# A change to a kernel

A Trainium2 kernel in raw Bass. Each change is traced through the code before it is run; then its result is given, and at the end why.

## The inputs

From the reference program:

~~~python
D_MODEL = 1024
BATCH = 1
SEQ = 2048
DEPTH = 1
M_HEADS = 4
M_DH = D_MODEL // 8
M_W = M_HEADS * M_DH
M_CHUNK = 64
CONV_K = 4
F_HEADS = 8
F_DH = D_MODEL // 16
F_W = F_HEADS * F_DH
Q_BLOCK = 128
D_MIX = M_W + F_W
EPS = 1e-6
SPLITS = (M_W, M_W, M_W, M_W, M_W, M_HEADS, M_HEADS,
          F_W, F_W, F_W, F_W, F_HEADS)
SPLIT_IDX = [int(s) for s in np.cumsum(SPLITS)[:-1]]
D_IN = int(sum(SPLITS))
kernel_name = "hymba_mlstm_fox_adaln_layer"
_drawn_inputs = setup_inputs
def setup_inputs(seed: int = 0) -> dict:
    key = jax.random.key(seed)
    ks = jax.random.split(key, 16)
    f32 = jnp.float32
    x = jax.random.normal(ks[0], (BATCH, SEQ, D_MODEL), f32)
    c = jax.random.normal(ks[1], (BATCH, D_MODEL), f32)
    norm_g = 1.0 + 0.02 * jax.random.normal(ks[2], (DEPTH, D_MODEL), f32)
    w_ada = 0.5 * D_MODEL ** -0.5 * jax.random.normal(ks[3], (DEPTH, D_MODEL, 3 * D_MODEL), f32)
    b_ada = 0.02 * jax.random.normal(ks[4], (DEPTH, 3 * D_MODEL), f32)
    w_in = D_MODEL ** -0.5 * jax.random.normal(ks[5], (DEPTH, D_MODEL, D_IN), f32)
    conv_w = CONV_K ** -0.5 * jax.random.normal(ks[6], (DEPTH, CONV_K, 2 * M_W), f32)
    conv_b = 0.01 * jax.random.normal(ks[7], (DEPTH, 2 * M_W), f32)
    b_igate = 0.1 * jax.random.normal(ks[8], (DEPTH, M_HEADS), f32)
    b_fgate_m = (jnp.linspace(3.0, 6.0, M_HEADS, dtype=f32)[None, :]
                 + 0.1 * jax.random.normal(ks[9], (DEPTH, M_HEADS), f32))
    mlstm_norm_g = 1.0 + 0.02 * jax.random.normal(ks[10], (DEPTH, M_W), f32)
    b_fgate_f = (jnp.linspace(1.0, 5.0, F_HEADS, dtype=f32)[None, :]
                 + 0.1 * jax.random.normal(ks[11], (DEPTH, F_HEADS), f32))
    fox_qnorm_g = 1.0 + 0.02 * jax.random.normal(ks[12], (DEPTH, F_DH), f32)
    fox_knorm_g = 1.0 + 0.02 * jax.random.normal(ks[13], (DEPTH, F_DH), f32)
    w_out = D_MIX ** -0.5 * jax.random.normal(ks[14], (DEPTH, D_MIX, D_MODEL), f32)
    return {"x": x, "c": c, "norm_g": norm_g, "w_ada": w_ada, "b_ada": b_ada,
            "w_in": w_in, "conv_w": conv_w, "conv_b": conv_b, "b_igate": b_igate,
            "b_fgate_m": b_fgate_m, "mlstm_norm_g": mlstm_norm_g, "b_fgate_f": b_fgate_f,
            "fox_qnorm_g": fox_qnorm_g, "fox_knorm_g": fox_knorm_g, "w_out": w_out}
def setup_inputs(seed=0):
    import zlib
    import numpy as np
    out = dict(_drawn_inputs(seed))
    spreads = {}
    factors = {'norm_g': 6.396,
     'b_ada': 2.937,
     'conv_b': 64.0,
     'b_igate': 64.0,
     'mlstm_norm_g': 29.023,
     'fox_qnorm_g': 8.0,
     'fox_knorm_g': 8.0}
    for name, (base, spread) in spreads.items():
        noise = np.random.default_rng([zlib.crc32(name.encode()), seed]).standard_normal(out[name].shape)
        drawn = base * np.exp(spread * noise) if base else spread * noise
        out[name] = __import__('jax').numpy.asarray(drawn.astype(out[name].dtype))
    for name, factor in factors.items():
        out[name] = (out[name] * factor).astype(out[name].dtype)
    return out
~~~

## The kernel

This version passes the check below. Parts that the changes do not touch are left out, as marked.

~~~python
import math
from contextlib import ExitStack
import concourse.bass as bass
from concourse import mybir
F32 = mybir.dt.float32
F32R = mybir.dt.float32r
ALU = mybir.AluOpType
ACT = mybir.ActivationFunctionType
AX_X = mybir.AxisListType.X
P = 128
D_MODEL = 1024
SEQ = 2048
EPS = 1e-6
KT = D_MODEL // P
TT = SEQ // P
NB = 512
TB = SEQ // NB
M_HEADS, M_DH = 4, 128
F_HEADS, F_DH = 8, 64
M_W, F_W = M_HEADS * M_DH, F_HEADS * F_DH
CONV_K = 4
M_GATES = 5 * M_W
F_Q = M_GATES + 2 * M_HEADS
F_GATES = F_Q + 4 * F_W
D_IN = F_GATES + F_HEADS
M_TILES = 5 * M_W // P
F_TILES = 4 * F_W // P
U_TILES = M_TILES + F_TILES
HEADS_IN_TILE = P // F_DH
ADA_ROWS = (CONV_K + 1) * 2 * M_HEADS + 2 + M_HEADS
PARAM_ROWS = ADA_ROWS + 3 * KT
CHUNK = 128
CHUNKS = SEQ // CHUNK
A_FV, A_MV, A_MO, A_MQ, A_MK, A_MZ, A_FZ = (i * M_HEADS for i in range(7))
COL_G, COL_WS, COL_EM = range(3)
NORM_GAIN = (CONV_K + 1) * 2 * M_HEADS + 2
# ... lines 37 to 42 stand in the diff
def modulate_and_project(nc, block, a, scratch, keep, fox):
    with ExitStack() as ctx:
        def sb(name, shape, dt=F32):
            return ctx.enter_context(nc.sbuf_tensor("a_" + name, shape, dt))
        def sem(name):
            return ctx.enter_context(nc.semaphore("a_" + name))
        params, qk_gain = keep["params"], keep["qk_gain"]
        w_land, w_hi, w_lo = keep["w_in_land"], keep["w_in_hi"], keep["w_in_lo"]
        h_hi = sb("h_hi", [P, KT, SEQ], F32R)
        with nc.sbuf_tensor("a_ada_rows", [P, KT, SEQ], F32) as ada_land:
            pass
        h_lo = sb("h_lo", [P, KT, SEQ], F32R)
        ident = keep["ident"]
        head_mean = sb("head_mean", [P, P], F32R)
        par_rows = keep["modulated"][0:PARAM_ROWS, 0, 0:P]
        gate_bias = sb("gate_bias", [GATE_ROWS, 1])
# ... lines 59 to 61 left out
        with ExitStack() as late:
            def lsb(name, shape, dt=F32):
                return late.enter_context(nc.sbuf_tensor("a1_" + name, shape, dt))
# ... lines 65 to 86 left out
            unused = [squares[:, :, :], h_hi[:, KT - 2:, SEQ - NB:]]
# ... lines 88 to 126 left out
            HC = M_HEADS * CHUNKS
            assert F_HEADS * CHUNKS == P and CHUNK == P
            spare = work[:, :].rearrange("p (i c) -> p i c", c=CHUNK)
# ... lines 130 to 138 left out
            decay = lsb("decay", [M_HEADS, CHUNKS])
            to_turn = pre_low[0:HC]
# ... lines 141 to 170 left out
            G = M_HEADS
            LOADS = ((2, 3 * G - 2, F_Q + 2 * P), (3 * G, 2 * G, 2 * M_W), (5 * G, 2 * G, 0), (7 * G, G, 4 * M_W),
# ... lines 173 to 176 left out
            PARTS = [slice(0, (TB - 1) * NB), slice((TB - 1) * NB, SEQ)]
# ... lines 178 to 181 left out
            def _(sp):
# ... lines 183 to 210 left out
                for first, count, column in LOADS:
# ... lines 212 to 240 left out
                load_fox_z(sp, scratch, fox, 0, 0)
                sp.wait_ge(fox["z_landed"][0], 16)
            @block.gpsimd
            def _(pool):
# ... lines 245 to 274 left out
                pool.dma_start(scratch["gate_rows"], stage[0:GATE_ROWS, 0, :]).then_inc(stored, 16)
# ... lines 276 to 293 left out
                for kind, row, heads in ((FF, ROW_FF, F_HEADS), (F, ROW_F, M_HEADS), (I, ROW_I, M_HEADS)):
                    for buf, first in ((pre, row), (pre_low, row + ROW_LOW)):
                        pool.dma_start(buf[0:heads * CHUNKS, kind, :], scratch["gate_rows"][first:first + heads, :].rearrange(
                            "h (c t) -> (h c) t", t=CHUNK)).then_inc(rows_loaded, 16)
# ... lines 298 to 301 left out
                pool.dma_start(as_rows("f_end"), neg_sum[:, CHUNK - 1:]).then_inc(ends_stored, 16)
                pool.wait_ge(step["b_ready"], 1)
                pool.dma_start(as_rows("b_end"), b_sum[:, CHUNK - 1:]).then_inc(ends_stored, 16)
                pool.wait_ge(step["local_ready"], 1)
                pool.dma_start(as_rows("g_end"), g_local[:, CHUNK - 1:]).then_inc(ends_stored, 16)
# ... lines 307 to 313 left out
                pool.dma_start(scratch["m_prev"], m_next[:, 0:CHUNKS]).then_inc(carries_stored, 16)
# ... lines 315 to 317 left out
                pool.dma_start(m_col[:, :], as_rows("m_prev")).then_inc(carries_loaded, 16)
# ... lines 319 to 321 left out
                pool.dma_start(scratch["m_decay"], decay[:, :]).then_inc(gates_stored, 16)
                store_array(TURN + 7)
                pool.wait_ge(step["neg_all_ready"], 1)
                pool.dma_start(scratch["f_negF"].rearrange("h (c t) -> (h c) t", t=CHUNK), neg_all[:, :]
                               ).then_inc(gates_stored, 16)
                pool.wait_ge(step["g_max_ready"], 1)
                pool.dma_start(scratch["m_G"].rearrange("h (c t) -> (h c) t", t=CHUNK), g_max[:, :]).then_inc(gates_stored, 16)
                pool.wait_ge(step["exponentials"], 1)
                pool.dma_start(scratch["to_turn"], to_turn[:, :, :]).then_inc(gates_stored, 16)
# ... lines 331 to 337 left out
            def _(dve):
# ... lines 339 to 349 left out
                def inverse(i):
                    dve.wait_ge(rms_ready, i + 1)
                    dve.reciprocal(rstd[:, 2 * i:2 * i + 2], rms[:, 2 * i:2 * i + 2]).then_inc(rstd_ready, 1)
                def normalize(i):
                    inverse(i)
                    dve.wait_ge(rstd_ready, i + 1)
                    for t in range(2):
                        dve.tensor_scalar(x_pairs[i % RING][:, t], x_pairs[i % RING][:, t], rstd[:, 2 * i + t:2 * i + t + 1], None,
                                          ALU.mult).then_inc(x_scaled, 1)
# ... lines 359 to 368 left out
                inverse(0)
                inverse(1)
# ... lines 371 to 392 left out
                inverse(2)
                inverse(3)
# ... lines 395 to 402 left out
                for b in range(TB):
                    for k in range(KT):
                        split_h(b, k)
                        if 0 < b < TB - 1 and k in (2, 5):
                            normalize((b + 1) * G_PAIRS + (k == 5))
# ... lines 408 to 461 left out
                def gate_scans():
# ... lines 463 to 471 left out
                    dve.tensor_sub(to_turn[:, 0, :], pre[0:HC, I, :], b_sum[:, :]).then_inc(step["g_ready"], 1)
                    dve.wait_ge(step["g_ready"], 1)
                    dve.tensor_tensor_scan(out=g_local[:, :], data0=zeros[:, :], data1=to_turn[:, 0, :], initial=MASKED,
                                           op0=ALU.add, op1=ALU.max).then_inc(step["local_ready"], 1)
                def gate_carries():
# ... lines 477 to 482 left out
                    dve.tensor_max(decay[:, :], m_next[:, 0:CHUNKS], m_ends[:, 1, :]).then_inc(step["last_ready"], 1)
                    dve.wait_ge(step["last_ready"], 1)
                    dve.tensor_sub(decay[:, :], m_next[:, 0:CHUNKS], decay[:, :]).then_inc(step["decay_log"], 1)
                def gate_exponents():
# ... lines 487 to 491 left out
                    dve.tensor_add(to_turn[:, 2, :], b_sum[:, :], g_max[:, :]).then_inc(step["m_sum"], 1)
                    dve.tensor_scalar(to_turn[:, 1, :], to_turn[:, 0, :], g_max[:, CHUNK - 1:], None, ALU.subtract
                                      ).then_inc(step["exponents"], 1)
                    dve.wait_ge(step["m_sum"], 1)
                    dve.tensor_scalar(to_turn[:, 2, :], to_turn[:, 2, :], -1.0, EXP_MAX, ALU.mult, ALU.min
# ... lines 497 to 511 left out
                for kind, factor in ((0, 1.0), (1, float(M_DH) ** -0.5)):
                    with dve.Fori(0, G // 2) as n:
                        for par in range(2):
# ... lines 515 to 518 left out
                            for s in range(1, CONV_K):
                                dve.scalar_tensor_tensor(
                                    out=work[:, s:], in0=u_copy[:, par, 0:SEQ - s],
# ... lines 522 to 670 left out
            def _(act):
# ... lines 672 to 734 left out
                for j in range(TURN, TURN + 2 * G):
# ... lines 736 to 743 left out
                    if j == TURN + 5:
                        act.wait_ge(step["decay_log"], 1)
                        act.activation(decay[:, :], decay[:, :], ACT.Exp).then_inc(step["decay_ready"], 1)
                    if j == TURN + 7:
                        act.wait_ge(step["exponents"], 2)
                        act.activation(to_turn[:, 1:3, :], to_turn[:, 1:3, :], ACT.Exp).then_inc(step["exponentials"], 1)
# ... lines 750 to 769 left out
                with act.Fori(0, (END - SILU) // 2 - 1) as n:
                    for par in range(2):
                        sigmoid(par, n * 2 + par + SILU, 0, slice(0, SEQ))
                sigmoid(0, END - 2, 0, slice(0, SEQ))
# ... lines 774 to 776 left out
def load_fox_q(sp, scratch, fox, pair, J):
    sp.dma_start(fox["q"][J].bitcast(F32), scratch["qkT"][:, pair * P:(pair + 1) * P, J * NB:(J + 1) * NB].rearrange(
        "s p c -> p s c")).then_inc(fox["landed"][J], 16)
def load_fox_k(sp, scratch, fox, pair, c):
    rows = slice(F_W + pair * P, F_W + (pair + 1) * P)
    sp.dma_start(fox["k"][c].bitcast(F32), scratch["qkT"][:, rows, c * NB:(c + 1) * NB].rearrange(
        "s p c -> p s c")).then_inc(fox["landed"][c], 16)
def load_fox_neg_f(sp, scratch, fox, pair, c):
    sp.dma_start(fox["neg_f"][c], scratch["f_negF"][pair * HEADS_IN_TILE:(pair + 1) * HEADS_IN_TILE, c * NB:(c + 1) * NB]
                 .unsqueeze(0).broadcast_to([P, HEADS_IN_TILE, NB])).then_inc(fox["landed"][c], 16)
FOX_LANDED = 3 * 16
def load_fox_v(sp, scratch, fox, half, pair):
    cols = slice(half * SEQ // 2, (half + 1) * SEQ // 2)
    sp.dma_start(fox["v_tok"][:, :, :, :].rearrange("p t h d -> p (t h d)")[:, cols],
                 scratch["arrays"][(A_FV + pair) * P:(A_FV + pair + 1) * P, cols]).then_inc(fox["v_landed"][half], 16)
def fox_z(fox, pair, J):
    return fox["first_z"] if (pair, J) == (0, 0) else fox["gate_z"][:, J * NB:(J + 1) * NB]
def load_fox_z(sp, scratch, fox, pair, J):
    cols = slice(J * NB, (J + 1) * NB)
    sp.dma_start(fox_z(fox, pair, J), scratch["arrays"][(A_FZ + pair) * P:(A_FZ + pair + 1) * P, cols]
                 ).then_inc(fox["z_landed"][J == TB - 1], 16)
def forgetting_heads(nc, block, a, scratch, keep, fox, w_land):
    with ExitStack() as ctx:
        def sb(name, shape, dt=F32):
            return ctx.enter_context(nc.sbuf_tensor("f_" + name, shape, dt))
        def psum(name, shape):
            return ctx.enter_context(nc.psum_tensor("f_" + name, shape, F32))
        def sem(name):
            return ctx.enter_context(nc.semaphore("f_" + name))
        QT = NB // P
        GROUPS = TT // QT
        HP = HEADS_IN_TILE
        PAIRS = F_HEADS // HP
# ... lines 810 to 813 left out
        landed, v_landed, z_landed = fox["landed"], fox["v_landed"], fox["z_landed"]
        W_LAND = KT * D_MODEL
        BLOCK2 = (GROUPS - 1) * NB
        IN_W = W_LAND // BLOCK2
        REST = (HP * QT - IN_W) * BLOCK2
        after = fox["after"]
# ... lines 820 to 822 left out
        rests = [sb(f"probs_rest{i}", [P, REST]) for i in range(2)]
# ... lines 824 to 826 left out
        probs_t = [sb("probs_t", [P, HP, NB])[:, :, :], heads(keep["work"][:, HP * NB:2 * HP * NB])]
# ... lines 828 to 830 left out
        inv_sum = sb("inv_sum", [P, QT, HP])
        ident, mask = keep["ident"], keep["mask"]
        other = sb("probs_other", [P, W_LAND])
# ... lines 834 to 848 left out
        t_psum = sem("t_psum")
# ... lines 850 to 857 left out
        assert HP == 2 and GROUPS == 4 and IN_W * BLOCK2 <= W_LAND
# ... lines 859 to 865 left out
            width = (J + 1) * NB
            row = {0: h * QT + r, 1: h * QT + r, 2: h * QT + r, 3: (r - 2) * HP + h if r > 1 else h}[J]
            in_rest = J == 0 or (J == 2 and row >= IN_W) or (J == 3 and r == 1)
            first = (row - IN_W if J == 2 and in_rest else row) * width
            return (rests if in_rest else mains)[region][:, first + cols.start:first + cols.stop]
        def key_tiles(J):
            return QT * (J + 1)
        def columns_of(J, kt):
            return max(0, kt - QT * J) * P
        STEPS = [(n, J, kt) for n in range(PAIRS) for J in range(GROUPS) for kt in range(key_tiles(J))]
        CHUNKS_OF = [(n, J, r, c, NB if c < J else (r + 1) * P, c == J)
                     for n in range(PAIRS) for J in range(GROUPS) for r in range(QT) for c in range(J + 1)]
        PER_PAIR = len(STEPS) // PAIRS
# ... lines 879 to 885 stand in the diff
        def on_vector(use):
            kind, n, J, kt, h = use
            return kind == "inverse" or (h == 1 and (J == GROUPS - 1 or kt % 2 == 1))
        TAKEN = []
        for use in USES:
            TAKEN.append(sum(on_vector(x) == on_vector(use) for x in USES[:len(TAKEN) + 1]))
        def taken(eng, u):
            if u >= 0:
                eng.wait_ge(taken_by_dve if on_vector(USES[u]) else copied_by_act, TAKEN[u])
        def group_index(n, J):
            return n * GROUPS + J
        def step_index(n, J, kt):
# ... lines 898 to 905 left out
        def produced(s):
            if s >= POINTS[-1][0]:
                return POINTS[-1][1]
            (s0, c0), (s1, c1) = next(pair for pair in zip(POINTS, POINTS[1:]) if pair[0][0] <= s < pair[1][0])
# ... lines 910 to 916 left out
        for s in range(len(STEPS)):
            following = STEPS[s + 1][:2] if s + 1 < len(STEPS) and STEPS[s + 1][2] == 0 else None
            here = []
            while at < len(ROWS):
                m, row = ROWS[at]
                ready = m < produced(s - 1) and len(here) < 2 and sum(x[-1] for x in here) + row[-1] <= WIDEST
                if not (ready or (following is not None and row[:2] == following)):
                    break
                here.append(row)
                at += 1
            EXPS.append(here)
        assert at == len(ROWS) and produced(-1) == QT
        memory = fox["memory"]
# ... lines 930 to 939 stand in the diff
                if c == 3:
# ... lines 941 to 949 stand in the diff
                             y_out[:, J % 2, :]).then_inc(y_stored[J % 2], 16)
            def all_logits_of(n, J):
                sp.wait_ge(s_used, HP * (n * PER_PAIR + sum(QT * (i + 1) for i in range(J + 1))))
            for n in range(PAIRS):
                more = n + 1 < PAIRS
                for J in range(2):
                    store_y(n, J)
                    if (n, J) == (0, 0):
                        sp.wait_ge(z_landed[0], 3 * 16)
                    if more:
                        load_fox_z(sp, scratch, fox, n + 1, J)
                if more:
                    for J in range(3):
                        all_logits_of(n, J)
                        load_fox_q(sp, scratch, fox, n + 1, J)
                    all_logits_of(n, 3)
                    for c in range(GROUPS):
                        load_fox_k(sp, scratch, fox, n + 1, c)
# ... lines 968 to 973 stand in the diff
                    first_loads()
# ... lines 975 to 984 stand in the diff
                    load_fox_v(sp, scratch, fox, 0, n + 1)
                store_y(n, 3)
                if more:
                    load_fox_z(sp, scratch, fox, n + 1, 3)
                    sp.wait_ge(pv_done, step_index(n, 3, TT - 1) + 1)
                    load_fox_v(sp, scratch, fox, 1, n + 1)
            memory_rest(ALL_STORED)
        @block.gpsimd
        def _(pool):
            pool.wait_ge(fox["mask_ready"], 1)
            for n in range(PAIRS):
                for J in range(GROUPS):
                    pool.wait_ge(landed[J], (n + 1) * FOX_LANDED)
# ... lines 998 to 1011 left out
            pool.wait_ge(t_psum, USE_OF["inverse", PAIRS - 1, GROUPS - 1, None, None] + 1)
            memory["gpsimd"](pool)
        @block.tensor
        def _(pe):
            def scores(m):
                n, J, r, c, width, last = CHUNKS_OF[m]
                if r == 0 and c == 0:
                    pe.wait_ge(landed[J], (n + 1) * FOX_LANDED)
# ... lines 1020 to 1030 left out
            def turn(n, J, kt):
                for h in range(HP):
                    u = USE_OF["probs", n, J, kt, h]
# ... lines 1034 to 1039 left out
                    ins.then_inc(t_psum, 1)
                if kt == INV_AT:
                    u = USE_OF["inverse", n, J, None, None]
# ... lines 1043 to 1047 left out
                    ins.then_inc(t_psum, 1)
            def product(s, n, J, kt):
                for h in range(HP):
                    taken(pe, USE_OF["probs", n, J, kt, h])
                for half in range(2):
                    if kt == half * TT // 2 and J == kt // QT:
                        pe.wait_ge(v_landed[half], (n + 1) * 16)
# ... lines 1055 to 1063 left out
            def first_scores(chunks):
                if 0 in chunks:
                    pe.wait_ge(after["half_free"], U_TILES + 1)
                for m in chunks:
                    scores(m)
            memory_early, memory_rest = memory["tensor"](pe)
# ... lines 1070 to 1072 left out
            for s, step in enumerate(STEPS):
                more = s + 1 < len(STEPS)
                if s == EARLY_FROM:
# ... lines 1076 to 1078 left out
                for m in new:
                    scores(m)
                if more:
                    turn(*STEPS[s + 1])
                product(s, *step)
            pe.wait_ge(y_ready, PAIRS * GROUPS)
            memory_rest()
        @block.vector
        def _(dve):
# ... lines 1088 to 1105 left out
            def copies(s):
                n, J, kt = STEPS[s]
                for h in range(HP):
                    u = USE_OF["probs", n, J, kt, h]
                    if on_vector(USES[u]):
                        first = columns_of(J, kt)
                        dve.wait_ge(t_psum, u + 1)
# ... lines 1113 to 1122 left out
            def gate(n, J):
                u = USE_OF["inverse", n, J, None, None]
                dve.wait_ge(t_psum, u + 1)
# ... lines 1126 to 1131 left out
            def output(n, J):
                dve.wait_ge(pv_done, step_index(n, J, key_tiles(J) - 1) + 1)
                taken(dve, USE_OF["inverse", n, J, None, None])
# ... lines 1135 to 1139 left out
            memory_early, memory_rest = memory["vector"](dve)
# ... lines 1141 to 1158 left out
            memory_rest()
        @block.scalar
        def _(act):
            act.preload_act_table_set("natural_log_exp_and_others")
            memory_early, memory_rest = memory["scalar"](act)
# ... lines 1164 to 1168 left out
            def copies(s):
                n, J, kt = STEPS[s]
                for h in range(HP):
                    u = USE_OF["probs", n, J, kt, h]
                    if not on_vector(USES[u]):
                        first = columns_of(J, kt)
                        act.wait_ge(t_psum, u + 1)
# ... lines 1176 to 1197 left out
                    for row in EXPS[s]:
                        exponential(*row)
                memory_early(s)
            act.wait_ge(y_ready, PAIRS * GROUPS)
            memory_rest(w_landed, ALL_STORED)
def memory_buffers(nc):
    H, W = M_HEADS, M_DH + 1
    with ExitStack() as ctx:
        def sb(name, shape, dt=F32):
            return ctx.enter_context(nc.sbuf_tensor("m_" + name, shape, dt))
        def psum(name, shape):
            return ctx.enter_context(nc.psum_tensor("m_" + name, shape, F32))
        mem = {"w_hi": sb("w_hi", [P, KT, D_MODEL], F32R),
# ... lines 1211 to 1221 stand in the diff
        mem["result"] = sb("result", [P, 2, D_MODEL])
        for name in ("gated", "normed"):
            mem[name] = sb(name, [P, H, M_DH])
        for name in ("z_in", "g_max", "w_in", "diff", "q_w"):
            mem[name] = sb(name, [P, 2, H, CHUNK])
        mem["k_w"] = sb("k_w", [P, H, M_DH])
# ... lines 1228 to 1233 stand in the diff
        mem["ps_out"] = psum("ps_out", [P, D_MODEL // NB, NB])
    return mem
def memory_heads_and_output(nc, ctx, a, scratch, keep, w_land, out, mem):
    def sem(name):
        return ctx.enter_context(nc.semaphore("m_" + name))
    H, W = M_HEADS, M_DH + 1
    ON = D_MODEL // NB
    q_in, k_in = (keep["w_in_land"][:, i].rearrange("p k n -> p (k n)").rearrange("p (i h c) -> p i h c", i=2, h=H)
                  for i in range(2))
    (w_hi, w_lo, y, ones, future, decay, m_prev, o_in, gate, v_in, state, scores, to_turn, den, stats, moments, rstd, result,
     gated, normed, z_in, g_max, w_in, diff, q_w, k_w, x_in, update) = (mem[name] for name in (
         "w_hi", "w_lo", "y", "ones", "future", "decay", "m_prev", "o_in", "gate", "v_in", "state", "scores", "to_turn", "den",
         "stats", "moments", "rstd", "result", "gated", "normed", "z_in", "g_max", "w_in", "diff", "q_w", "k_w", "x_in", "update"))
    ps_m, ps_y, ps_s, ps_k, ps_out = (mem[name] for name in ("ps_m", "ps_y", "ps_s", "ps_k", "ps_out"))
# ... lines 1248 to 1250 left out
    def at(i):
        return slice(i * W, (i + 1) * W)
    numerators = ps_m[:, 0:2, 0:2 * W].rearrange("p b (h w) -> p b h w", w=W)
    num = [ps_m[:, h // 2, at(h % 2)] for h in range(H)]
# ... lines 1255 to 1264 left out
    gate_landed = sem("gate_landed")
# ... lines 1266 to 1268 left out
    landed = [sem(f"landed{i}") for i in range(2)]
# ... lines 1270 to 1304 left out
    LOADS, LATE_LOADS = 5, 2
    def sync_parts(sp):
        def tile_rows(first, c):
            return scratch["arrays"][first * P:(first + H) * P, bass.ds(c * CHUNK, CHUNK)].rearrange("(h p) t -> p h t", p=P)
        def load(par, c):
            for buf, src in ((k_in[:, par], tile_rows(A_MK, c)), (q_in[:, par], tile_rows(A_MQ, c)),
                             (g_max[:, par], scratch["m_G"][:, bass.ds(c * CHUNK, CHUNK)].unsqueeze(0).broadcast_to(
                                 [P, H, CHUNK])),
                             (v_in[:, par, :, 0:M_DH], tile_rows(A_MV, c)), (o_in[:, par], tile_rows(A_MO, c))):
                sp.dma_start(buf, src).then_inc(landed[par], 16)
        def load_late(par, c):
            sp.dma_start(z_in[:, par], tile_rows(A_MZ, c)).then_inc(late_landed[par], 16)
            sp.dma_start(y[:, par, H:KT, :], scratch["yT"][:, bass.ds(c * CHUNK, CHUNK)].rearrange(
                "(k p) t -> p k t", p=P)).then_inc(late_landed[par], 16)
        def load_x(par, c):
            sp.dma_start(x_in[:, par, :], a["x"][0, bass.ds(c * CHUNK, CHUNK), :]).then_inc(x_landed[par], 16)
        def store(par, c):
            sp.wait_ge(added, c + 3)
            sp.dma_start(out[0, bass.ds(c * CHUNK, CHUNK), :], result[:, par, :]).then_inc(stored[par], 16)
        def load_carry(name, buf):
            sp.dma_start(buf[:, :, :], scratch[name].unsqueeze(0).broadcast_to([P, H, CHUNKS])).then_inc(rows_landed, 16)
# ... lines 1326 to 1348 stand in the diff
                    store(par, n * 2 + par)
                    load_x(par, n * 2 + par + 2)
            reload(1, CHUNKS - 1)
            for par in range(2):
                store(par, CHUNKS - 4 + par)
                load_x(par, CHUNKS - 2 + par)
            store(0, CHUNKS - 2)
            for b in range(ON):
                cols = slice(b * NB, (b + 1) * NB)
                sp.wait_ge(last_added, b + 1)
                sp.dma_start(out[0, SEQ - CHUNK:, cols], result[:, 1, cols]).then_inc(last_stored, 16)
# ... lines 1360 to 1366 stand in the diff
        pool.wait_ge(const_ready, 3)
        pool.affine_select(out=future[:, :], in_=future[:, :], compare_op=ALU.is_ge, fill=MASKED, base=0,
                           pattern=[[1, CHUNK]], channel_multiplier=-1).then_inc(const_ready, 1)
        for par in range(2):
            pool.sem_inc(stored[par], 16)
        def weigh(par, c):
            pool.wait_ge(win_ready, c + 1)
            pool.tensor_tensor(out=q_w[:, par], in0=q_in[:, par], in1=w_in[:, par], op=ALU.mult
                               ).then_inc(qw_ready, 1)
        def add(par, n, c):
            pool.wait_ge(out_taken, c + 2)
            pool.wait_ge(x_landed[par], (n + 1) * 16)
            pool.wait_ge(stored[par], (n + 1) * 16)
# ... lines 1380 to 1388 left out
    def tensor_parts(pe):
        def columns():
            pe.wait_ge(turn_landed, 16)
            HC = H * CHUNKS
            for i in range(3):
                ins = pe.transpose(ps_y[:, :, :].rearrange("p h t -> p (h t)")[:, i * HC:(i + 1) * HC],
                                   to_turn[:, i, :], ident[0:HC, 0:HC])
            ins.then_inc(cols_psum, 1)
        def gate_rows():
            pe.wait_ge(const_ready, 4)
            pe.wait_ge(gate_landed, 2 * 16)
            for b in range(ON):
                ins = pe.matmul(ps_gate[:, b * NB:(b + 1) * NB], ones[:, :], gate_sums[:, b * NB:(b + 1) * NB],
                                start=True, stop=True)
            ins.then_inc(gate_psum, 1)
        def score(par, n, c=None):
            pe.wait_ge(landed[par], (n + 1) * LOADS * 16)
            for h in range(H):
                ins = pe.matmul(bank(c, ps_s)[:, h, :], k_in[:, par, h, :], q_in[:, par, h, :], start=True, stop=True)
            ins.then_inc(s_psum, 1)
        def keys(par, c=None):
            if c is not None:
                pe.wait_ge(scores_ready, c + 1)
            for h in range(H):
                ins = pe.transpose(bank(c, ps_k)[:, h, :], k_in[:, par, h, :], ident[:, :])
            ins.then_inc(k_psum, 1)
        def products(par, c):
# ... lines 1416 to 1419 left out
            for h in range(H):
                pe.matmul(num[h], scores[:, h, :], v_in[:, par, h, :], start=True, stop=False)
                pe.matmul(num[h], q_w[:, par, h, :], state[:, par, h, :], start=False, stop=True)
            pe.wait_ge(kw_ready, c + 1)
            for h in range(H):
                ins = pe.matmul(new[h], k_w[:, h, :], v_in[:, par, h, :], start=True, stop=True)
            ins.then_inc(products_done, 1)
        def turn(c):
            pe.wait_ge(normed_ready, c + 1)
            for h in range(H):
                ins = pe.transpose(ps_y[:, h, :], normed[:, h, :], ident[:, :])
            ins.then_inc(y_psum, 1)
        def project(par, c, between, banks=(range(ON),), paced=False):
# ... lines 1433 to 1438 left out
                    for part, w in ((y_hi, w_hi), (y_hi, w_lo), (y_lo, w_hi)):
                        for b in group:
                            ins = pe.matmul(ps_out[:, b, :], part[:, par, k, :], w[:, k, b * NB:(b + 1) * NB],
                                            start=(k == 0 and part is y_hi and w is w_hi),
                                            stop=(k == KT - 1 and part is y_lo))
                    if k == KT - 1:
                        ins.then_inc(projected, 1)
                    if k in between:
                        between[k]()
        def early(s):
            if s == EARLY_FROM:
                columns()
# ... lines 1451 to 1468 stand in the diff
            def following():
                score(1 - par, n)
                keys(1 - par)
            project(1 - par, c - 1, {1: following, 5: lambda: turn(c)}, paced=paced)
        def main():
            chunk_after(1, 1, 1, True)
            chunk_after(0, 2, 1)
            with pe.Fori(1, CHUNKS // 2 - 1) as n:
                for par in (1, 0):
                    chunk_after(par, n * 2 + 2 - par, n + 1)
            products(1, CHUNKS - 1)
            project(0, CHUNKS - 2, {5: lambda: turn(CHUNKS - 1)})
            project(1, CHUNKS - 1, {}, [[b] for b in range(ON)])
        return early, main
    def vector_parts(dve):
# ... lines 1484 to 1487 left out
        def begin():
            dve.memset(state[:, 0], 0.0).then_inc(state_zero, 1)
# ... lines 1490 to 1495 left out
            dve.tensor_copy(keep["gate_cols"][:, :, :, :].rearrange("p s h c -> p (s h c)"),
                            ps_y[:, :, :].rearrange("p h t -> p (h t)")[:, 0:3 * H * CHUNKS]).then_inc(cols_ready, 1)
# ... lines 1498 to 1500 left out
        def differences(par, n, c):
            dve.wait_ge(landed[par], (n + 1) * LOADS * 16)
            g_col = keep["gate_cols"][:, COL_G, :, bass.ds(c, 1)].broadcast_to([P, H, CHUNK])
            dve.tensor_sub(diff[:, par], g_col, g_max[:, par]).then_inc(diff_ready, 1)
            dve.wait_ge(diff_ready, c + 1)
            dve.scalar_tensor_tensor(out=diff[:, par], in0=diff[:, par], scalar=0.0,
                                     in1=future[:, :].unsqueeze(1).broadcast_to([P, H, CHUNK]),
                                     op0=ALU.min, op1=ALU.add).then_inc(masked, 1)
        def weighted_keys(par, c):
            dve.wait_ge(k_psum, c + 1)
            ws_col = keep["gate_cols"][:, COL_WS, :, bass.ds(c, 1)].broadcast_to([P, H, CHUNK])
            dve.tensor_mul(k_w[:, :, :], bank(c, ps_k)[:, :, :], ws_col).then_inc(kw_ready, 1)
        def weighted_scores(par, c):
            dve.wait_ge(weights_ready, c + 1)
            dve.wait_ge(s_psum, c + 1)
            dve.tensor_mul(scores[:, :, :], bank(c, ps_s)[:, :, :], diff[:, par]).then_inc(scores_ready, 1)
        def divide(par, c):
# ... lines 1518 to 1527 left out
            for h in range(H):
# ... lines 1529 to 1532 left out
        def carry(par, c):
            for h in range(H):
                ins = dve.scalar_tensor_tensor(out=state[:, 1 - par, h, :], in0=state[:, par, h, :],
                                               scalar=decay[:, h, bass.ds(c, 1)],
                                               in1=new[h], op0=ALU.mult, op1=ALU.add)
            ins.then_inc(state_ready, 1)
        def moments_of(c):
            dve.wait_ge(hidden_ready, c + 2)
            for h in range(H):
# ... lines 1542 to 1545 left out
            for h in range(H):
                ins = dve.bn_aggr(moments[:, h, :], stats[:, h, :])
            ins.then_inc(moments_ready, 1)
        def normalize(c):
            dve.wait_ge(rstd_ready, c + 1)
            for h in range(H):
                ins = dve.tensor_scalar(normed[:, h, :], gated[:, h, :], moments[:, h, 0:1], rstd[:, h:h + 1],
                                        ALU.subtract, ALU.mult)
            ins.then_inc(normed_ready, 1)
        def gate_heads(par, n, c):
            dve.wait_ge(y_psum, c + 1)
            dve.wait_ge(late_landed[par], (n + 1) * LATE_LOADS * 16)
            for h in range(H):
                ins = dve.scalar_tensor_tensor(out=y[:, par, h, :], in0=ps_y[:, h, :],
                                               scalar=keep["params"][:, NORM_GAIN + h:NORM_GAIN + h + 1],
                                               in1=z_in[:, par, h, :], op0=ALU.mult, op1=ALU.mult)
            ins.then_inc(y_ready, 1)
        def low_part(par, c):
            dve.wait_ge(yhi_ready, c + 1)
            dve.tensor_sub(y_lo[:, par], y[:, par], y_hi[:, par].bitcast(F32)).then_inc(y_split, 1)
        def residual(par, c):
            dve.wait_ge(projected, c + 1)
            dve.wait_ge(added, c + 1)
            dve.tensor_mul(update[:, par, :], ps_out[:, :, :].rearrange("p b n -> p (b n)"), gate[:, :]
                           ).then_inc(out_taken, 1)
        def early(s):
            if s == EARLY_FROM:
                begin()
# ... lines 1574 to 1598 stand in the diff
            carry(par, c)
            moments_of(c)
            if following:
                differences(1 - par, *following)
                weighted_keys(1 - par, following[1])
                weighted_scores(1 - par, following[1])
            normalize(c)
            gate_heads(par, n, c)
            low_part(par, c)
        def main():
            low_weights(range(KT))
            dve.wait_ge(gate_ready, 1)
            with dve.Fori(0, CHUNKS // 2 - 1) as n:
# ... lines 1612 to 1626 left out
        return early, main
    def scalar_parts(act):
# ... lines 1629 to 1631 left out
        def carried_weight(par, n, c):
            act.wait_ge(landed[par], (n + 1) * LOADS * 16)
            for h in range(H):
                ins = act.activation(w_in[:, par, h, :], g_max[:, par, h, :], ACT.Exp,
                                     bias=m_prev[:, h, bass.ds(c, 1)], scale=-1.0)
            ins.then_inc(win_ready, 1)
        def weights(par, c):
            act.wait_ge(masked, c + 1)
            act.activation(diff[:, par], diff[:, par], ACT.Exp).then_inc(weights_ready, 1)
        def root(c):
            act.wait_ge(moments_ready, c + 1)
            act.activation(rstd[:, :], moments[:, :, 1], ACT.Ln, bias=keep["eps"][:, 0:1]).then_inc(log_ready, 1)
            act.wait_ge(log_ready, c + 1)
            act.activation(rstd[:, :], rstd[:, :], ACT.Exp, scale=-0.5).then_inc(rstd_ready, 1)
        def high(par, n, c):
            act.wait_ge(y_ready, c + 1)
            act.wait_ge(late_landed[par], (n + 1) * LATE_LOADS * 16)
            act.activation(y_hi[:, par], y[:, par], ACT.Copy).then_inc(yhi_ready, 1)
        def early(s):
            if s == EARLY_FROM:
# ... lines 1652 to 1663 stand in the diff
            for y_stored, count in fox_stored:
                act.wait_ge(y_stored, count)
            high_weights(range(6, KT))
            with act.Fori(0, CHUNKS // 2 - 1) as n:
                for par in (1, 0):
                    c = n * 2 + 2 - par
                    carried_weight(1 - par, n + 1, c + 1)
                    root(c)
                    weights(1 - par, c + 1)
                    high(par, n + 1 - par, c)
            root(CHUNKS - 1)
            high(1, CHUNKS // 2 - 1, CHUNKS - 1)
        return early, main
    return {"sync": sync_parts, "gpsimd": pool_main, "tensor": tensor_parts, "vector": vector_parts, "scalar": scalar_parts,
            "carries": (decay, m_prev)}
_INS = ["x", "c", "norm_g", "w_ada", "b_ada", "w_in", "conv_w", "conv_b", "b_igate", "b_fgate_m",
        "mlstm_norm_g", "b_fgate_f", "fox_qnorm_g", "fox_knorm_g", "w_out"]
def layer(nc, a, out):
    def dram(name, shape):
        return nc.dram_tensor("scratch_" + name, shape, F32).ap()
    scratch = {
        "gate": dram("gate", (P, D_MODEL)),
        "gate_rows": dram("gate_rows", (GATE_ROWS, SEQ)),
        "qkT": dram("qkT", (2, 2 * F_W, SEQ)),
        "arrays": dram("arrays", (7 * M_W, SEQ)),
        "f_negF": dram("f_negF", (F_HEADS, SEQ)),
        "m_G": dram("m_G", (M_HEADS, SEQ)),
        "m_prev": dram("m_prev", (M_HEADS, CHUNKS)),
        "m_decay": dram("m_decay", (M_HEADS, CHUNKS)),
        "to_turn": dram("to_turn", (M_HEADS * CHUNKS, 3, CHUNK)),
# ... lines 1694 to 1697 left out
        "yT": dram("yT", (F_W, SEQ)),
    }
    with ExitStack() as ctx:
        keep = {
            "params": ctx.enter_context(nc.sbuf_tensor("params", [P, PARAM_ROWS], F32)),
            "gate_cols": ctx.enter_context(nc.sbuf_tensor("gate_cols", [P, 3, M_HEADS, CHUNKS], F32)),
            "eps": ctx.enter_context(nc.sbuf_tensor("eps", [P, 1], F32)),
            "qk_gain": ctx.enter_context(nc.sbuf_tensor("qk_gain", [P, 2 * M_HEADS], F32)),
# ... lines 1706 to 1711 left out
        fox = {"landed": [ctx.enter_context(nc.semaphore(f"fox_landed{i}")) for i in range(TB)]}
        keep["ident"] = ctx.enter_context(nc.sbuf_tensor("ident", [P, P], F32))
        mem = memory_buffers(nc)
        with ExitStack() as outer:
            def osb(name, shape, dt=F32):
                return outer.enter_context(nc.sbuf_tensor(name, shape, dt))
            for name, shape in (("mask", [P, P]), ("part_max", [P, TB, HEADS_IN_TILE, NB // P, TB]),
                                ("neg_max", [P, TB, HEADS_IN_TILE, NB // P]), ("row_sum", [P, TB, NB // P, HEADS_IN_TILE]),
                                ("u_copy", [P, 2, SEQ]), ("work", [P, SEQ]), ("stage", [P, 2, SEQ])):
# ... lines 1721 to 1732 left out
            fox["z_landed"] = [outer.enter_context(nc.semaphore(f"z_landed{i}")) for i in range(2)]
# ... lines 1734 to 1739 left out
            fox["gate_z"] = osb("gate_z", [P, SEQ])
            fox["v_landed"] = [outer.enter_context(nc.semaphore(f"v_landed{i}")) for i in range(2)]
            fox["memory"] = memory_heads_and_output(nc, outer, a, scratch, keep, w_land, out, mem)
            forgetting_heads(nc, block, a, scratch, keep, fox, w_land)
def kernel(**inputs):
# ... lines 1745 to 1754 left out
    out = nc.dram_tensor("out_0", (1, SEQ, D_MODEL), F32, kind="ExternalOutput").ap()
# ... lines 1756 to 1758 left out
~~~

## The check

Each version is built for the chip and then run in the instruction-level simulator with its race detector on. The run must end, and the outputs must be finite and agree with the reference within bounds. A version can fail by a data race, a semaphore race, a deadlock, NaN or inf, wrong values, a read of memory that it has not written, or a refusal by the build. The simulator fills memory that was never written with NaN and refuses most reads of bytes that still belong to an earlier tile.

## Change 1, to the kernel above

~~~diff
--- before.py
+++ after.py
@@ -37,6 +37,7 @@
 EXP_MAX = 88.0
 MASKED = -1e30
 EARLY_FROM = 147
+TAIL = 1544
 ROW_I, ROW_F, ROW_FF = 0, 32, 64
 ROW_LOW = 16
 GATE_ROWS = ROW_FF + ROW_LOW + F_HEADS
@@ -879,7 +880,7 @@
         LAST_CHUNK = [m for m, chunk in enumerate(CHUNKS_OF) if chunk[-1]]
         assert len(CHUNKS_OF) == len(STEPS)
         INV_AT = 2
-        WIDEST = SEQ + P
+        WIDEST = 2 * BLOCK2
         USES = [use for n, J, kt in STEPS for use in
                 [("probs", n, J, kt, 0), ("probs", n, J, kt, 1)] + ([("inverse", n, J, None, None)] if kt == INV_AT else [])]
         USE_OF = {use: u for u, use in enumerate(USES)}
@@ -930,10 +931,9 @@
         ALL_STORED = [(y_stored[i], PAIRS * GROUPS // 2 * 16) for i in range(2)]
         @block.sync
         def _(sp):
-            first_loads, load_late, load_carry, memory_rest = memory["sync"](sp)
+            first_loads, load_late, load_carry, load_again, memory_rest = memory["sync"](sp)
             sp.wait_ge(after["u_psum"], U_TILES + 2)
             load_fox_v(sp, scratch, fox, 0, 0)
-            sp.wait_ge(v_landed[0], 16)
             for c in range(2, GROUPS):
                 load_fox_q(sp, scratch, fox, 0, c)
                 load_fox_k(sp, scratch, fox, 0, c)
@@ -941,9 +941,12 @@
                     sp.wait_ge(after["stored"], (U_TILES + 2) * 16)
                 load_fox_neg_f(sp, scratch, fox, 0, c)
                 if c == 2:
-                    for J in range(1, GROUPS):
-                        load_fox_z(sp, scratch, fox, 0, J)
+                    sp.wait_ge(landed[c], FOX_LANDED)
+                    load_fox_z(sp, scratch, fox, 0, 1)
+            sp.wait_ge(landed[3], FOX_LANDED)
             load_fox_v(sp, scratch, fox, 1, 0)
+            for J in range(2, GROUPS):
+                load_fox_z(sp, scratch, fox, 0, J)
             def store_y(n, J):
                 sp.wait_ge(y_ready, group_index(n, J) + 1)
                 sp.dma_start(scratch["yT"][n * P:(n + 1) * P, J * NB:(J + 1) * NB],
@@ -968,6 +971,8 @@
                         load_fox_neg_f(sp, scratch, fox, n + 1, c)
                     load_fox_q(sp, scratch, fox, n + 1, 3)
                 else:
+                    for name, buf in zip(("m_decay", "m_prev"), memory["carries"]):
+                        load_carry(name, buf)
                     all_logits_of(n, 3)
                     sp.wait_ge(diagonal_ready, PAIRS * GROUPS * (2 * QT - 1))
                     sp.wait_ge(t_psum, USE_OF["probs", n, 3, 0, 0])
@@ -975,10 +980,10 @@
                     sp.wait_ge(y_ready, group_index(n, 2) + 1)
                     sp.wait_ge(y_stored[0], (group_index(n, 0) // 2 + 1) * 16)
                     load_late(0, 0)
-                    sp.wait_ge(t_psum, USE_OF["inverse", n, 3, None, None] + 1)
-                    load_carry("m_decay", memory["carries"][0])
                     sp.dma_start(w_land[:, :, :], a["w_out"][0].rearrange("(k p) n -> p k n", p=P)).then_inc(w_landed, 16)
                 store_y(n, 2)
+                if not more:
+                    load_again(0, 2)
                 if more:
                     load_fox_z(sp, scratch, fox, n + 1, 2)
                     sp.wait_ge(pv_done, step_index(n, 3, TT // 2 - 1) + 1)
@@ -1211,11 +1216,11 @@
                "y": sb("y", [P, 2, KT, CHUNK]),
                "ones": sb("ones", [P, P]),
                "future": sb("future", [P, CHUNK]),
-               "decay": sb("decay", [P, H, CHUNKS]),
+               "room_of_inverse": sb("room_of_inverse", [P, H, CHUNKS]),
                "o_in": sb("o_in", [P, 2, H, M_DH]),
                "gate": sb("gate", [P, D_MODEL])}
         sb("room_of_w_land", [P, KT, D_MODEL])
-        small = {"v_in": [2, H, W], "state": [2, H, W], "scores": [H, CHUNK], "to_turn": [3, CHUNK], "m_prev": [H, CHUNKS],
+        small = {"v_in": [2, H, W], "state": [2, H, W], "scores": [H, CHUNK], "to_turn": [3, CHUNK], "room_of_neg_f": [H, CHUNKS],
                  "den": [2, H], "stats": [H, nc.vector.BN_STATS_DIM], "moments": [H, 2], "rstd": [H]}
         for name, shape in small.items():
             mem[name] = sb(name, [H * CHUNKS if name == "to_turn" else P] + shape)
@@ -1228,6 +1233,9 @@
         for name in ("x_in", "update"):
             mem[name] = sb(name, [P, 2, D_MODEL])
         mem["w_lo"] = sb("w_lo", [P, KT, D_MODEL], F32R)
+        sb("room_of_probs_other", [P, TAIL])
+        for name in ("decay", "m_prev"):
+            mem[name] = sb(name, [P, H, CHUNKS])
         mem["ps_m"] = psum("ps_m", [P, 3, NB])
         for name in ("ps_y", "ps_s", "ps_k"):
             mem[name] = psum(name, [P, H, CHUNK])
@@ -1326,23 +1334,29 @@
         def first_loads():
             sp.dma_start(to_turn[:, :, :], scratch["to_turn"]).then_inc(turn_landed, 16)
             load(0, 0)
-            load_carry("m_prev", m_prev)
+            sp.wait_ge(landed[0], LOADS * 16)
             sp.dma_start(gate_sums, scratch["gate"]).then_inc(gate_landed, 16)
             sp.dma_start(gate[:, :], a["b_ada"][0:1, 2 * D_MODEL:].broadcast_to([P, D_MODEL])).then_inc(gate_landed, 16)
+            sp.wait_ge(gate_landed, 2 * 16)
             load(1, 1)
-        def reload(par, c):
+            sp.wait_ge(landed[1], LOADS * 16)
+        def load_again(par, c):
             sp.wait_ge(state_ready, c)
             sp.wait_ge(hidden_ready, c)
             load(par, c)
+        def reload_late(par, c):
             sp.wait_ge(y_split, c - 1)
             load_late(par, c)
+        def reload(par, c):
+            load_again(par, c)
+            reload_late(par, c)
         def main(fox_stored):
             load_late(1, 1)
             for par in range(2):
                 load_x(par, par)
             for y_stored, count in fox_stored:
                 sp.wait_ge(y_stored, count)
-            reload(0, 2)
+            reload_late(0, 2)
             with sp.Fori(0, CHUNKS // 2 - 2) as n:
                 for par in range(2):
                     reload(1 - par, n * 2 + par + 3)
@@ -1360,7 +1374,7 @@
             sp.wait_ge(stored[0], 16 + CHUNKS // 2 * 16)
             sp.wait_ge(stored[1], 16 + (CHUNKS // 2 - 1) * 16)
             sp.wait_ge(last_stored, ON * 16)
-        return first_loads, load_late, load_carry, main
+        return first_loads, load_late, load_carry, load_again, main
     def pool_main(pool):
         for buf, value in ((v_in[:, :, :, M_DH:W], 1.0), (ones[:, :], 1.0), (future[:, :], 0.0)):
             pool.memset(buf, value).then_inc(const_ready, 1)
@@ -1451,18 +1465,18 @@
             if s == EARLY_FROM + 1:
                 pe.wait_ge(cols_ready, 1)
                 score(0, 0, 0)
-                gate_rows()
             if s == EARLY_FROM + 3:
                 keys(0, 0)
+                gate_rows()
+            if s == EARLY_FROM + 5:
                 pe.wait_ge(gate_ready, 1)
-            if s == EARLY_FROM + 4:
                 products(0, 0)
-            if s == EARLY_FROM + 7:
+            if s == EARLY_FROM + 8:
                 turn(0)
-            if s == EARLY_FROM + 9:
+            if s == EARLY_FROM + 10:
                 pe.wait_ge(y_ready, 1)
                 score(1, 0, 1)
-            if s == EARLY_FROM + 10:
+            if s == EARLY_FROM + 11:
                 keys(1, 1)
         def chunk_after(par, c, n, paced=False):
             products(par, c)
@@ -1574,25 +1588,24 @@
                 differences(0, 0, 0)
             if s == EARLY_FROM + 1:
                 weighted_scores(0, 0)
+            if s == EARLY_FROM + 3:
+                weighted_keys(0, 0)
                 dve.wait_ge(gate_psum, 1)
                 dve.tensor_add(gate[:, :], ps_gate, gate[:, :]).then_inc(gate_ready, 1)
-            if s == EARLY_FROM + 3:
-                weighted_keys(0, 0)
-            if s == EARLY_FROM + 4:
+            if s == EARLY_FROM + 5:
                 divide(0, 0)
                 carry(0, 0)
                 moments_of(0)
-            if s == EARLY_FROM + 5:
+            if s == EARLY_FROM + 7:
+                normalize(0)
+            if s == EARLY_FROM + 8:
+                gate_heads(0, 0, 0)
+            if s == EARLY_FROM + 9:
+                low_part(0, 0)
                 differences(1, 0, 1)
-            if s == EARLY_FROM + 6:
-                normalize(0)
-            if s == EARLY_FROM + 7:
-                gate_heads(0, 0, 0)
-            if s == EARLY_FROM + 8:
-                low_part(0, 0)
-            if s == EARLY_FROM + 9:
+            if s == EARLY_FROM + 10:
                 weighted_scores(1, 1)
-            if s == EARLY_FROM + 10:
+            if s == EARLY_FROM + 11:
                 weighted_keys(1, 1)
         def chunk(par, c, n, following):
             divide(par, c)
@@ -1652,12 +1665,13 @@
                 act.wait_ge(rows_landed, 2 * 16)
                 carried_weight(0, 0, 0)
                 weights(0, 0)
+            if s == EARLY_FROM + 6:
+                root(0)
+            if s == EARLY_FROM + 8:
+                high(0, 0, 0)
+            if s == EARLY_FROM + 9:
                 carried_weight(1, 0, 1)
-            if s == EARLY_FROM + 5:
-                root(0)
                 weights(1, 1)
-            if s == EARLY_FROM + 7:
-                high(0, 0, 0)
         def main(w_landed, fox_stored):
             act.wait_ge(w_landed, 16)
             high_weights(range(6))
~~~

### Trace

1. Hunks, in order.
- `TAIL = 1544`: a new constant.
- `WIDEST`: 2176 becomes 2*1536 = 3072, which changes the packing of `EXPS`.
- Sync start: the `v_landed[0]` wait goes, waits on `landed[2]` and `landed[3]` come in, and z tiles 2 and 3 move later.
- Last pair: both `load_carry` calls move ahead of the logits wait. The `t_psum` wait before the `w_land` load goes. `load_again(0, 2)` is added after `store_y(3, 2)`.
- `memory_buffers`: `decay` and `m_prev` move behind `w_lo` plus 1544 floats, and room tensors hold their old places.
- `first_loads` gains waits, and `reload` is split in two.
- The tensor, vector and scalar early stages shift, the last to `EARLY_FROM + 11`.

2. `WIDEST`. Rows of J=2 are at most 1536 wide, so two now share a step. Mixed pairs such as 1024+1152 and 2048+128 were already allowed. J=1 pairs (at most 2048) were already allowed, and two J=3 rows (at least 3328) are still refused. Readiness stays `m < produced(s - 1)`, and the two-row limit stays. The waits inside `exponential` are left out. The printed lines show no cycle, but this place stays partly unseen.

3. Sync start. `landed[2]` receives q, k and neg_f, 3*16 = 48 = `FOX_LANDED`, all issued before the wait. `landed[3]` is the same. Neither wait depends on a consumer. The tensor engine still has its own `pe.wait_ge(v_landed[half], (n + 1) * 16)`, so the removed wait only paced the queue.

4. Could `z_landed[0]` be met by the wrong tile? Tile 0 is waited for at 16 in the earlier phase. Tiles 1 and 2 then raise it to 48. The old order had both in flight together too; the new order only delays tile 2. SP's `z_landed[0], 3 * 16` comes after all three are issued, and pair 1's reload follows it. The gate's own count is left out, but no additional overlap between the two increments is created.

5. Carry placement, in floats from the start of `mem`. `w_hi` 8192, `y` to 10240, `ones` and `future` to 10496, room to 10560, `o_in` and `gate` to 12608, `room_of_w_land` to 20800. The small tensors reach about 23868 with six statistics words. `result` reaches 25916, `gated` and `normed` 26940, the five pairs 32060, `k_w` 32572, `x_in` and `update` 36668, `w_lo` 44860, the tail 46404. The two carries then take 128 floats, ending near 46532, or 186,128 bytes. The `keep` tensors in front are partly left out, so the total against about 208 KiB cannot be formed. Named parts of `keep` are modest.

6. Do the carries overlap live probabilities when loaded before the last logits wait? The name `room_of_probs_other` says that the tail covers the rest of `other`, an 8192-float buffer. The forgetting allocations are only partly printed, so the exact end cannot be proved. Phase-one buffers at that height are finished, since SP has already passed the stores of (3,0) and (3,1). The placement appears sized to clear `other`; residual doubt remains.

7. Carry readers. Scalar waits `rows_landed, 2 * 16` before `carried_weight(0,0,0)`. `decay` is read in `carry` at step 152, downstream of `win_ready`, `qw_ready` and the products. Both names are still fetched through `mem`.

8. The removed `t_psum` wait. It protected the old `decay` over the inverse room, which no transfer now writes. Does the `w_out` load need it? It still follows `y_ready` for group (3,2), so that group's products are done. The old wait only reached step 146's inverse, not the remaining turns of J=3, so it could not have been guarding J=3 rows in `w_land`.

9. `first_loads`. `landed[0]` gets five loads, 80 = `LOADS * 16`; the gate gets 32; `landed[1]` gets 80. All are issued before their waits. Reads at +0 to +3 only arrive later.

10. Can `load_again(0, 2)` deadlock SP? It waits for `state_ready` 2 and `hidden_ready` 2, and SP has not yet issued `store_y(3, 3)`. Scalar's main waits for that store through `fox_stored`, and vector's main needs all the high weights. If `state_ready` started at 0, a count of 2 would need chunk 1's carry in main, and a cycle would form.

11. The initial counts. `moments_of(0)` waits `hidden_ready` 2, so hidden starts one ahead, and a count of c means chunk c-2. The same helper uses `y_split, c - 1` where there is no offset, yet `state_ready, c`. That difference indicates `state_ready` also starts at 1, in the left-out part of `begin`. Chunk 0's `carry` at step 152 then satisfies it, and its inputs were issued by SP earlier.

12. Does the moved reload overwrite chunk 0 early? Its carry follows the products, which follow the score and the weighting; `hidden_ready` covers `o_in`. These are the waits the former `reload(0, 2)` had. `z_in` and `y` remain behind `y_split` in `reload_late`. `landed[0]` then reaches 160 for `score(0, 1)`.

13. Early stages. Keys at +3 wait `scores_ready` 1 from vector +1. Gate rows at +3 feed vector's `gate_psum` wait at +3. Products at +5 follow `gate_ready`. The order is then moments +5, root +6, normalize +7, turn and heads +8, high +8, low part +9, differences +9, scalar weights +9, score and weighted scores +10, keys and weighted keys +11. Every wait points to an equal or earlier stage. Vector's +8 wait needs tensor's +8 turn, whose `normed_ready` comes at vector +7. The last stage is 158, below 160.

14. PSUM. `gate_rows` now follows `keys`. Formerly keys were written while vector could still be reading `ps_gate`, so those banks are separate; the Trainium skill on PSUM says two engines on one bank and quadrant collide. Likewise `score` preceded `gate_rows` with its reader free to overlap. Products still stay behind `gate_ready`.

15. Weighing. The riskiest access is the earlier `load_again(0, 2)`, closed by `state_ready, c` and `hidden_ready, c` if the start counts are as step 11 infers. Behind it come the carry addresses and the space total. No printed line breaks a count or an order, so the forecast is that it passes.

Verdict before the run: it passes the check (chance of passing: 76 in 100).

### Result

The version passed the check. It also gave the right result on a Trainium2 chip.

## Why change 1 passed

A near version failed with a data race:

~~~text
RaceCondition: Single-core race (core 0)
WRITE(stage) without proper synchronization with prior op WRITE(m_o_in) that updates m_landed0 to 80, but this WRITE only waited on m_landed0 >= 0. The prior op is SDMA packets on HWDGE queue of SP (qSPDynamicHW) engines 0,1,2,3,4,5,6,7,8,9,10,11,12,13,14,15 (#154 on engine 0).
Prior Instruction I-2687 :  SP DMACopy out=[dt.float32@m_o_in_set:[[1024, 128], [128, 4], [1, 128]]] in=[dt.float32@scratch_arrays_set+2097152:[[2048, 128], [262144, 4], [1, 128]]] queue=qSPDynamicHW mode=Copy oob_is_err=True cce_op=AluOpType.bypass single_packet=False ant_dge_precooked=True  update:S[m_landed0]+=16
[cut]
~~~

From that version to this one:

~~~diff
--- before.py
+++ after.py
@@ -38,5 +38,5 @@
 MASKED = -1e30
 EARLY_FROM = 147
-TAIL = 1672
+TAIL = 1544
 ROW_I, ROW_F, ROW_FF = 0, 32, 64
 ROW_LOW = 16
@@ -1217,8 +1217,9 @@
                "ones": sb("ones", [P, P]),
                "future": sb("future", [P, CHUNK]),
+               "room_of_inverse": sb("room_of_inverse", [P, H, CHUNKS]),
                "o_in": sb("o_in", [P, 2, H, M_DH]),
                "gate": sb("gate", [P, D_MODEL])}
         sb("room_of_w_land", [P, KT, D_MODEL])
-        small = {"v_in": [2, H, W], "state": [2, H, W], "scores": [H, CHUNK], "to_turn": [3, CHUNK],
+        small = {"v_in": [2, H, W], "state": [2, H, W], "scores": [H, CHUNK], "to_turn": [3, CHUNK], "room_of_neg_f": [H, CHUNKS],
                  "den": [2, H], "stats": [H, nc.vector.BN_STATS_DIM], "moments": [H, 2], "rstd": [H]}
         for name, shape in small.items():
~~~

The tightest place is where `o_in` begins. `memory_buffers` leaves its `ExitStack` before the `outer` buffers are allocated, so by the printed code both groups start at the same base and overlap.

In floats per partition, `mask`, `part_max`, `neg_max` and `row_sum` take 128+128+32+32 = 320; `u_copy` ends at 4416, `work` at 6464 and `stage` at 10560. On the other side `w_hi`, `y`, `ones` and `future` end at 10496, and `room_of_inverse` (4*16 = 64) moves `o_in` to 10560, the end of `stage`. `load(0, 0)` therefore never touches it.

The near version lacks that room, so `o_in` starts at 10496 and covers the last 64 floats of `stage`. Its message names that pair: a WRITE(stage) that waited only on `m_landed0 >= 0` after the WRITE(m_o_in). The writer is cut; the room's name makes the inverse likely.

The near `TAIL` of 1672 is 1544+128, so the carries stay at one address in both versions and are not what differs. Before the change `decay` held those 64 floats, and its load followed the `t_psum` inverse wait. The deciding rule, that overlapping bytes need an ordering, comes from the message.

The trace in hindsight. The forecast was right, but for incomplete reasons. Step 5 came nearest: it put `o_in` after a room ending at 10560, yet never set that against the end of `stage`, also 10560. Step 8 saw that no transfer now writes the inverse room, but not that the room also holds `o_in` off `stage`.

Step 4 is false in "the new order only delays tile 2": tile 1 now also waits for `landed[2]`, and tile 3 moves behind `landed[3]`. No count changes.

Steps 2, 5, 6, 11 and 14 rested on left-out lines or on names. The pass settles their doubts for the run: the carries raise no race, the space suffices, and `state_ready` reaches 2 before SP's last y store, as step 11 inferred.

To carry over. When buffers of a later phase are laid over an earlier phase's by allocation order, sum both lists to the float: removing or moving a small tensor shifts every later one, and its place may have kept an early load off bytes still being written.
